# A change to a kernel

A Trainium2 kernel in Tile for eight cores. Each change is traced through the code before it is run; then its result is given, and at the end why.

## The inputs

From the reference program:

~~~python
D_MODEL = 1024
BATCH = 1
SEQ = 256
DEPTH = 1
HEAD_DIM = 64
N_DIFF_HEADS = D_MODEL // HEAD_DIM // 2
DIFF_QK_DIM = HEAD_DIM // 2
N_DIL_HEADS = D_MODEL // HEAD_DIM // 2
N_HEADS_TOTAL = N_DIFF_HEADS + N_DIL_HEADS
MIX_WIDTH = N_HEADS_TOTAL * HEAD_DIM
DIL_PATTERNS = ((128, 1), (512, 4), (2048, 16))
Q_BLOCK = 128
N_EXPERTS = 32
TOP_K = 4
D_FF = D_MODEL
SWIGLU_LIMIT = 7.0
SWIGLU_ALPHA = 1.702
MOE_BLOCK = 256
NORM_EPS = 1e-5
DIFF_Q_COLS = N_DIFF_HEADS * 2 * DIFF_QK_DIM
DIFF_K_COLS = N_DIFF_HEADS * 2 * DIFF_QK_DIM
DIFF_V_COLS = N_DIFF_HEADS * HEAD_DIM
DIL_Q_COLS = N_DIL_HEADS * HEAD_DIM
DIL_K_COLS = N_DIL_HEADS * HEAD_DIM
DIL_V_COLS = N_DIL_HEADS * HEAD_DIM
IN_COLS = DIFF_Q_COLS + DIFF_K_COLS + DIFF_V_COLS + DIL_Q_COLS + DIL_K_COLS + DIL_V_COLS
kernel_name = "hybrid_diffattn_dilated_moe_block"
_drawn_inputs = setup_float32
def setup_float32(seed: int = 0) -> dict:
    key = jax.random.key(0)
    ks = jax.random.split(key, 18)
    f32 = jnp.float32
    nrm = lambda k, shape, scale: jax.random.normal(k, shape, f32) * scale
    return {
        "x": nrm(ks[0], (BATCH, SEQ, D_MODEL), 1.0),
        "attn_norm_w": 1.0 + nrm(ks[1], (DEPTH, D_MODEL), 0.02),
        "w_in": nrm(ks[2], (DEPTH, D_MODEL, IN_COLS), D_MODEL ** -0.5),
        "diff_lambda_q1": nrm(ks[3], (DEPTH, DIFF_QK_DIM), 0.1),
        "diff_lambda_k1": nrm(ks[4], (DEPTH, DIFF_QK_DIM), 0.1),
        "diff_lambda_q2": nrm(ks[5], (DEPTH, DIFF_QK_DIM), 0.1),
        "diff_lambda_k2": nrm(ks[6], (DEPTH, DIFF_QK_DIM), 0.1),
        "diff_subln_w": 1.0 + nrm(ks[7], (DEPTH, HEAD_DIM), 0.02),
        "w_out": nrm(ks[8], (DEPTH, MIX_WIDTH, D_MODEL), MIX_WIDTH ** -0.5),
        "ffn_norm_w": 1.0 + nrm(ks[9], (DEPTH, D_MODEL), 0.02),
        "router_w": nrm(ks[10], (DEPTH, D_MODEL, N_EXPERTS), D_MODEL ** -0.5),
        "router_b": nrm(ks[11], (DEPTH, N_EXPERTS), 0.01),
        "w_gate_up": nrm(ks[12], (DEPTH, N_EXPERTS, D_MODEL, 2 * D_FF), D_MODEL ** -0.5),
        "b_gate_up": nrm(ks[13], (DEPTH, N_EXPERTS, 2 * D_FF), 0.01),
        "w_down": nrm(ks[14], (DEPTH, N_EXPERTS, D_FF, D_MODEL), D_FF ** -0.5),
        "b_down": nrm(ks[15], (DEPTH, N_EXPERTS, D_MODEL), 0.01),
        "final_norm_w": 1.0 + nrm(ks[16], (D_MODEL,), 0.02),
    }
def setup_float32(seed=0):
    import zlib
    import numpy as np
    out = dict(_drawn_inputs(seed))
    spreads = {}
    factors = {'b_gate_up': 8.0, 'b_down': 8.0, 'final_norm_w': 2.858}
    for name, (base, spread) in spreads.items():
        noise = np.random.default_rng([zlib.crc32(name.encode()), seed]).standard_normal(out[name].shape)
        drawn = base * np.exp(spread * noise) if base else spread * noise
        out[name] = __import__('jax').numpy.asarray(drawn.astype(out[name].dtype))
    for name, factor in factors.items():
        out[name] = (out[name] * factor).astype(out[name].dtype)
    return out
def setup_inputs():
    return {k: jnp.asarray(v).astype(jnp.bfloat16) for k, v in setup_float32(0).items()}
~~~

## The kernel

This version passes the check below.

~~~python
import math
import ml_dtypes
import numpy as np
import concourse.bass as bass
import concourse.tile as tile
from concourse import mybir
F32 = mybir.dt.float32
BF16 = mybir.dt.bfloat16
F16 = mybir.dt.float16
ACT = mybir.ActivationFunctionType
ALU = mybir.AluOpType
AX = mybir.AxisListType
ENG = mybir.EngineType
FB_ENG = (ENG.PE, ENG.DVE, ENG.Activation, ENG.Pool, ENG.SP)
SYNC_DEP = mybir.DependencyInfo(mybir.DependencyClass.Sync, mybir.DependencyReason.DATA)
CORES = ("core_a", "core_b", "hbm")
D = 1024
T = 256
NE_LOC = 4
SLOTS = 64
XTRA = T - SLOTS
NBUF = 15
PIECES = ((0, 512), (512, 768), (768, 1024))
LATE = 6
OWN = ((0, 64), (512, 32), (768, 32))
EPS = 1e-5
LIMIT = 7.0
ALPHA = 1.702
NEG = -1e30
LAM_INIT = 0.8 - 0.6 * math.exp(0.0)
def input_shard_spec():
    return {
        "w_out": (None, None, CORES),
        "router_w": (None, CORES, None),
        "w_gate_up": (None, CORES, None, None),
        "b_gate_up": (None, CORES, None),
        "w_down": (None, CORES, None, None),
        "b_down": (None, CORES, None),
    }
def _tables():
    q = np.arange(128)[:, None]
    slopes = 2.0 ** (-8.0 * np.arange(1, 17) / 16)
    bias = np.zeros((8, 128, 512), np.float32)
    d = q + 128 - np.arange(256)[None, :]
    ok = d >= 0
    m = (ok & (d <= 128)).astype(np.float64) + (ok & (d % 4 == 0)) + (ok & (d % 16 == 0))
    lnm = np.log(np.maximum(m, 1))
    for c in range(8):
        bias[c, :, 0:256] = np.where(ok, -slopes[2 * c] * d, NEG)
        bias[c, :, 256:512] = np.where(m > 0, -slopes[2 * c + 1] * d + lnm, NEG)
    tri = (np.arange(128)[:, None] < np.arange(128)[None, :]).astype(np.float32)
    iota = np.broadcast_to(np.arange(2 * SLOTS) % SLOTS - 256.0, (128, 2 * SLOTS))
    cb = np.concatenate([np.eye(128), tri, iota], axis=1).astype(ml_dtypes.bfloat16)
    cb2 = np.broadcast_to(np.arange(SLOTS, T) - 256.0, (128, XTRA)).astype(ml_dtypes.bfloat16)
    return cb, bias, cb2
def kernel(tc, ins, outs):
    nc = tc.nc
    out = outs[0]
    cb_np, bias_np, cb2_np = _tables()
    cb_d = nc.inline_tensor(cb_np, name="c_bf")
    cb2_d = nc.inline_tensor(np.ascontiguousarray(cb2_np), name="c_slots")
    bias_d = nc.inline_tensor(bias_np, name="c_bias")
    ms = tc.manual_schedule(engines={ENG.PE, ENG.DVE, ENG.Activation, ENG.Pool})
    ms.__enter__()
    pid_sp = nc.sync.partition_id()
    pid_pool = nc.gpsimd.partition_id()
    pid_dve = nc.vector.partition_id()
    from contextlib import ExitStack
    with ExitStack() as st:
        P = st.enter_context(tc.sbuf_pool(name="persist", bufs=1))
        W = st.enter_context(tc.sbuf_pool(name="weights", bufs=NBUF))
        mixall = P.tile([128, 8, 256], F16, name="mixall")
        lgall = P.tile([128, 8, 66], F32, name="lgall")
        x2all = P.tile([128, 8, 2, 128], BF16, name="x2all")
        recv = [P.tile([128, 8, 2 * w], BF16, name=f"recv{n}") for n, (_, w) in enumerate(OWN)]
        every = [P.tile([128, 8, 2 * w], BF16, name=f"every{n}") for n, (_, w) in enumerate(OWN[:2])]
        every.append(P.tile([128, 8, 38], F32, name="every2"))
        cc = st.enter_context(tc.collective(
            replica_groups=[list(range(8))],
            shared_outs=[mixall[:], lgall[:], x2all[:], *(t[:] for t in recv), *(t[:] for t in every)],
            sems=9,
        ))
        cb = P.tile([128, 256 + 2 * SLOTS], BF16, name="cb")
        ones = P.tile([128, 256], BF16, name="ones")
        half = P.tile([128, 2], F32, name="half")
        vec = P.tile([32, 128], BF16, name="vec")
        vecT = P.tile([128, 32], F32, name="vecT")
        bias = P.tile([128, 512], F32, name="bias")
        rw = P.tile([128, 32], BF16, name="rw")
        rb = P.tile([128, 32], BF16, name="rb")
        fnw = P.tile([128, 128], BF16, name="fnw")
        bgu = P.tile([128, 2048], BF16, name="bgu")
        bd = P.tile([128, 1024], BF16, name="bd")
        zeros = P.tile([128, 128], BF16, name="zeros")
        ident8 = P.tile([128, 128], BF16, name="ident8")
        epst = P.tile([128, 1], F32, name="epst")
        ident = cb[:, 0:128]
        tri = cb[:, 128:256]
        iota = cb[:, 256:256 + 2 * SLOTS]
        def rsqrt_mean(dst, tmp, ssum, n):
            nc.vector.tensor_scalar(tmp, ssum, 1.0 / n, EPS, ALU.mult, ALU.add)
            nc.gpsimd.tensor_tensor(dst, tmp, half[:, 0:dst.shape[1]], ALU.pow)
        with tc.sbuf_pool(name="phase_a", bufs=1) as A, tc.psum_pool(name="psum_a", bufs=8) as PA:
            x = [A.tile([128, D], BF16, name=f"x{i}") for i in range(2)]
            wi = A.tile([128, 8, 6, 64], BF16, name="wi")
            wo = A.tile([128, 8, 128], BF16, name="wo")
            onesf = A.tile([32, 128], F32, name="onesf")
            identh = A.tile([128, 128], F16, name="identh")
            colscale = A.tile([128, 1], F32, name="colscale")
            xsrc = ins["x"][0].rearrange("(i p) d -> i p d", p=128)
            nc.vector.memset(vec[:], 1.0)
            nc.sync.dma_start(out=x[0][:], in_=xsrc[0])
            nc.scalar.dma_start(out=x[1][:], in_=xsrc[1])
            nc.scalar.dma_start(out=cb[:], in_=cb_d[:, :])
            nc.scalar.dma_start(out=vec[0:8, :], in_=ins["attn_norm_w"][0].rearrange("(k p) -> k p", p=128))
            nc.scalar.dma_start(out=vec[8:16, :], in_=ins["ffn_norm_w"][0].rearrange("(k p) -> k p", p=128))
            wsrc = ins["w_in"][0].rearrange("(k p) (s e) -> p k s e", p=128, s=6)
            wdma = []
            for n, s in ((2, 1), (3, 4), (0, 0), (1, 3), (4, 2), (5, 5)):
                wdma.append(nc.sync.dma_start(out=wi[:, :, n, :], in_=wsrc[:, :, s, bass.ds(pid_sp * 64, 64)]))
            nc.gpsimd.dma_start(out=vec[16:17, 0:64], in_=ins["diff_subln_w"][:, :])
            for n, nm in enumerate(("q1", "k1", "q2", "k2")):
                nc.gpsimd.dma_start(out=vec[18 + n:19 + n, 0:32], in_=ins[f"diff_lambda_{nm}"][:, :])
            nc.gpsimd.dma_start(out=vec[17:18, :], in_=ins["ffn_norm_w"][:, bass.ds(pid_pool * 128, 128)])
            dmas = [wdma[0], wdma[1], wdma[3]]
            def load_chunk(src, kk, nm, pieces):
                t = W.tile([128, 4096], BF16, name=nm, tag="w")
                v = t[:].rearrange("p (k n) -> p k n", k=kk)
                for (a, b) in pieces:
                    d = nc.sync.dma_start(out=v[:, a:b], in_=src[:, a:b])
                    tc.add_manual_dep(d.ins, dmas[-3].ins.name, SYNC_DEP, reason="stream pacing")
                    dmas.append(d)
                return v
            wg, wd = {}, {}
            def load_gate_up(j):
                gsrc = ins["w_gate_up"][0, j].rearrange("(c k p) n -> c p k n", p=128, k=2)
                wg[j] = [load_chunk(gsrc[c], 2, f"wg{j}_{c}", ((0, 1), (1, 2))) for c in range(4)]
            def load_down(j):
                src = ins["w_down"][0, j].rearrange("(k p) n -> p k n", p=128)
                if j < NE_LOC - 1:
                    wd[j] = [load_chunk(src[:, 4 * c:4 * c + 4], 4, f"wd{j}_{c}", ((0, 2), (2, 4))) for c in range(2)]
                else:
                    t = W.tile([128, 4096], BF16, name=f"wd{j}_p1", tag="w")
                    t2 = W.tile([128, 4096], BF16, name=f"wd{j}_p23", tag="w")
                    v = [t[:], t2[:, 0:2048], t2[:, 2048:4096]]
                    wd[j] = []
                    for n, (a, b) in enumerate(PIECES):
                        vv = v[n].rearrange("p (k n) -> p k n", k=8)
                        wd[j].append(vv)
                        for ka, kb in (((0, 4), (4, 8)) if n < 2 else ((0, LATE), (LATE, 8))):
                            d = nc.sync.dma_start(out=vv[:, ka:kb, :], in_=src[:, ka:kb, a:b])
                            tc.add_manual_dep(d.ins, dmas[-3].ins.name, SYNC_DEP, reason="stream pacing")
                            dmas.append(d)
            for j in range(NE_LOC):
                load_gate_up(j)
                if j == NE_LOC - 1:
                    load_down(j - 1)
                if j != NE_LOC - 2:
                    load_down(j)
            nc.vector.memset(onesf[:], 1.0)
            nc.vector.memset(ones[:], 1.0)
            nc.vector.memset(half[:], -0.5)
            nc.vector.memset(colscale[:], 1.0)
            ssq = A.tile([128, 2], F32, name="ssq")
            mx = A.tile([128, 2], F32, name="mx")
            rx = A.tile([128, 2], F32, name="rx")
            sqs = [A.tile([128, D], BF16, name=f"sqs{i}") for i in range(2)]
            nc.vector.scalar_tensor_tensor(sqs[0][:], x[0][:], 1.0, x[0][:], ALU.mult, ALU.mult, accum_out=ssq[:, 0:1])
            nc.scalar.activation(sqs[1][:], x[1][:], ACT.Square, accum_out=ssq[:, 1:2])
            nc.vector.tensor_copy(identh[:], ident)
            nc.vector.tensor_scalar(ident8[:], ident, 0.125, None, ALU.mult)
            nc.vector.memset(epst[:], EPS)
            nc.vector.memset(zeros[:], 0.0)
            rsqrt_mean(rx[:], mx[:], ssq[:], D)
            nc.gpsimd.dma_start(out=bias[:], in_=bias_d[bass.ds(pid_pool, 1), :, :].rearrange("o p f -> p (o f)"))
            xs = A.tile([128, 2, 128], BF16, name="xs")
            xn = [A.tile([128, D], F16, name=f"xn{i}") for i in range(2)]
            xT = A.tile([128, 8, 256], F16, name="xT")
            for i in range(2):
                nc.vector.tensor_scalar(xn[i][:], x[i][:], rx[:, i:i + 1], None, ALU.mult)
                nc.gpsimd.tensor_copy(xs[:, i, :], x[i][:, bass.ds(pid_pool * 128, 128)])
            nc.gpsimd.dma_start(out=wo[0:64, :, :], in_=ins["w_out"][0, 0:512, :].rearrange("(h r) n -> r h n", h=8))
            nc.gpsimd.dma_start(out=wo[64:128, :, :], in_=ins["w_out"][0, 512:1024, :].rearrange("(h r) n -> r h n", h=8))
            nc.gpsimd.dma_start(out=rw[:], in_=ins["router_w"][0])
            nc.gpsimd.dma_start(out=rb[:], in_=ins["router_b"][0].partition_broadcast(128))
            pv = PA.tile([128, 32], BF16, name="pv", tag="ps")
            px = [PA.tile([128, 8, 128], F16, name=f"px{i}", tag="ps") for i in range(2)]
            for i in range(2):
                for k in range(8):
                    nc.tensor.transpose(px[i][:, k, :], xn[i][:, 128 * k:128 * k + 128], identh[:])
                if i == 0:
                    nc.tensor.transpose(pv[:], vec[:], ident[0:32, 0:32])
                    nc.vector.tensor_copy(vecT[:], pv[:])
            for i in range(2):
                nc.vector.tensor_mul(xT[:, 0:5, 128 * i:128 * i + 128], px[i][:, 0:5, :], vecT[:, 0:5].unsqueeze(2).to_broadcast([128, 5, 128]))
                for k in range(5, 8):
                    nc.scalar.activation(xT[:, k, 128 * i:128 * i + 128], px[i][:, k, :], ACT.Copy, scale=vecT[:, k:k + 1])
            lam = A.tile([128, 2], F32, name="lam")
            lprod = A.tile([32, 2], F32, name="lprod")
            neglam = A.tile([128, 1], F32, name="neglam")
            lrow = vecT[0:32, 18:22].rearrange("p (a b) -> p a b", b=2)
            plam = PA.tile([128, 2], F32, name="plam", tag="ps")
            nc.vector.tensor_mul(lprod[:], lrow[:, :, 0], lrow[:, :, 1])
            nc.vector.tensor_scalar(colscale[0:64, :], vecT[0:64, 16:17], 1.0 - LAM_INIT, None, ALU.mult)
            pq = PA.tile([128, 256], F32, name="pq", tag="ps")
            pk = PA.tile([128, 256], F32, name="pk", tag="ps")
            qT = A.tile([128, 256], F16, name="qT")
            kT = A.tile([128, 256], F16, name="kT")
            for (dst, s) in ((pk, 2), (pq, 0)):
                for k in range(8):
                    nc.tensor.matmul(dst[:], lhsT=wi[:, k, s:s + 2, :].rearrange("p a b -> p (a b)"), rhs=xT[:, k, :], start=(k == 0), stop=(k == 7))
            nc.tensor.matmul(plam[:], lhsT=onesf[:], rhs=lprod[:], start=True, stop=True)
            nc.vector.tensor_copy(kT[:], pk[:])
            nc.scalar.activation(lam[:], plam[:], ACT.Exp)
            nc.vector.tensor_copy(qT[:, 128:256], pq[:, 128:256])
            nc.scalar.copy(qT[:, 0:128], pq[:, 0:128])
            mixT = A.tile([128, 256], F16, name="mixT")
            mixT_ps = PA.tile([128, 256], F16, name="mixT_ps", tag="ps")
            tt, ee, ss, pds, pTs, mixs = [], [], [], [], [], []
            for i in range(2):
                nk = 128 * (i + 1)
                tt.append(A.tile([128, 3, nk], F32, name=f"t{i}"))
                ee.append(A.tile([128, 3, nk], F16, name=f"e{i}"))
                ss.append(A.tile([128, 16], F32, name=f"stat{i}"))
                pds.append(A.tile([128, nk], F16, name=f"pd{i}"))
                pTs.append(A.tile([128, 2, nk], F16, name=f"pT{i}"))
                mixs.append(A.tile([128, 2, 64], F16, name=f"mix{i}"))
            boff = {0: 128, 1: 0}
            V = A.tile([128, 2, 128], F16, name="V")
            for i in (1, 0):
                nk = 128 * (i + 1)
                t = tt[i]
                psd = [PA.tile([128, nk], F32, name=f"sd{i}{m}", tag="ps") for m in range(2)]
                psl = PA.tile([128, nk], F32, name=f"sl{i}", tag="ps")
                for m in range(2):
                    nc.tensor.matmul(psd[m][:], lhsT=qT[32 * m:32 * m + 32, 128 * i:128 * i + 128], rhs=kT[32 * m:32 * m + 32, 0:nk], start=True, stop=True)
                nc.tensor.matmul(psl[:], lhsT=qT[64:128, 128 * i:128 * i + 128], rhs=kT[64:128, 0:nk], start=True, stop=True)
                for m in range(2):
                    nc.vector.scalar_tensor_tensor(t[:, m, :], psd[m][:], 32 ** -0.5, bias[:, boff[i]:256], ALU.mult, ALU.add)
                nc.vector.scalar_tensor_tensor(t[:, 2, :], psl[:], 0.125, bias[:, 256 + boff[i]:512], ALU.mult, ALU.add)
                nc.vector.tensor_reduce(out=ss[i][:, 0:3], in_=t[:], op=ALU.max, axis=AX.X, negate=True)
            for i in range(2):
                pvv = PA.tile([128, 128], F32, name=f"pvv{i}", tag="ps")
                for k in range(8):
                    nc.tensor.matmul(pvv[:], lhsT=xT[:, k, 128 * i:128 * i + 128], rhs=wi[:, k, 4:6, :].rearrange("p a b -> p (a b)"), start=(k == 0), stop=(k == 7))
                nc.vector.tensor_copy(V[:, i, :], pvv[:])
            nc.vector.scalar_tensor_tensor(neglam[:], lam[:, 1:2], -LAM_INIT, lam[:, 0:1], ALU.add, ALU.subtract)
            for i in (1, 0):
                for m in range(3):
                    nc.scalar.activation(ee[i][:, m, :], tt[i][:, m, :], ACT.Exp, bias=ss[i][:, m:m + 1], accum_out=ss[i][:, 3 + m:4 + m])
            for i in (1, 0):
                e, stat = ee[i], ss[i]
                nc.vector.reciprocal(stat[:, 6:7], stat[:, 4:5])
                nc.vector.tensor_scalar(stat[:, 8:9], stat[:, 6:7], stat[:, 3:4], neglam[:], ALU.mult, ALU.mult)
                nc.vector.scalar_tensor_tensor(pds[i][:], e[:, 1, :], stat[:, 8:9], e[:, 0, :], ALU.mult, ALU.add)
                nc.vector.tensor_scalar(stat[:, 9:10], stat[:, 3:4], stat[:, 3:4], EPS, ALU.mult, ALU.mult)
                nc.vector.reciprocal(stat[:, 7:8], stat[:, 5:6])
            Us = []
            for i in (1, 0):
                nk = 128 * (i + 1)
                pT = pTs[i]
                pps = [PA.tile([128, nk], F16, name=f"pp{i}{g}", tag="ps") for g in range(2)]
                U = PA.tile([128, 2, 64], F32, name=f"U{i}", tag="ps")
                Us.append(U)
                for g, s in ((0, pds[i][:]), (1, ee[i][:, 2, :])):
                    for b in range(i + 1):
                        nc.tensor.transpose(pps[g][:, 128 * b:128 * b + 128], s[:, 128 * b:128 * b + 128], identh[:])
                nc.vector.tensor_copy(pT[:, 0, :], pps[0][:])
                nc.scalar.copy(pT[:, 1, :], pps[1][:])
                for g in (0, 1):
                    for b in range(i + 1):
                        nc.tensor.matmul(U[:, g, :], lhsT=pT[:, g, 128 * b:128 * b + 128], rhs=V[:, b, 64 * g:64 * g + 64], start=(b == 0), stop=(b == i))
            for i in (1, 0):
                U, stat, mix = Us[1 - i], ss[i], mixs[i]
                scr = A.tile([128, 64], F32, name=f"scr{i}")
                nc.scalar.activation(scr[:], U[:, 0, :], ACT.Square, accum_out=stat[:, 10:11])
                nc.vector.scalar_tensor_tensor(stat[:, 11:12], stat[:, 10:11], 1.0 / 64, stat[:, 9:10], ALU.mult, ALU.add)
                nc.gpsimd.tensor_tensor(stat[:, 12:13], stat[:, 11:12], half[:, 0:1], ALU.pow)
                nc.scalar.activation(mix[:, 1, :], U[:, 1, :], ACT.Copy, scale=stat[:, 7:8])
            for i in (1, 0):
                U, stat, mix = Us[1 - i], ss[i], mixs[i]
                nc.vector.tensor_scalar(mix[:, 0, :], U[:, 0, :], stat[:, 12:13], None, ALU.mult)
                nc.tensor.transpose(mixT_ps[:, 128 * i:128 * i + 128], mix[:].rearrange("p g d -> p (g d)"), identh[:])
            nc.vector.tensor_scalar(mixT[:], mixT_ps[:], colscale[:], None, ALU.mult)
            rwf = A.tile([128, 32], F32, name="rwf")
            nc.vector.tensor_scalar(rwf[:], rw[:], vecT[:, 17:18], None, ALU.mult)
            inc = cc.remote_dma_broadcast_einops(mixall[:], mixT[:], remote_sem=cc.sems[0], repeat="R p f -> S p R f")
            cc.wait_inc(cc.sems[0], inc, acquire=[mixall[:]])
            nc.gpsimd.dma_start(out=bgu[0:128:32, :], in_=ins["b_gate_up"][0])
            nc.gpsimd.dma_start(out=bd[0:128:32, :], in_=ins["b_down"][0])
            fo = 0
            for base, w in OWN:
                nc.gpsimd.dma_start(out=fnw[:, fo:fo + w], in_=ins["final_norm_w"][bass.ds(pid_pool * w + base, w)].partition_broadcast(128))
                fo += w
            po = PA.tile([128, 256], F32, name="po", tag="ps")
            for k in range(8):
                nc.tensor.matmul(po[:], lhsT=wo[:, k, :], rhs=mixall[:, k, :], start=(k == 0), stop=False)
            for i in range(2):
                nc.tensor.matmul(po[:, 128 * i:128 * i + 128], lhsT=xs[:, i, :], rhs=ident, start=False, stop=(i == 1))
            x2T = A.tile([128, 256], F32, name="x2T")
            nc.vector.tensor_copy(x2T[:, 0:128], po[:, 0:128])
            nc.scalar.copy(x2T[:, 128:256], po[:, 128:256])
            x2b = A.tile([128, 2, 128], BF16, name="x2b")
            lgp = A.tile([128, 2, 33], F32, name="lgp")
            pts = []
            for i in range(2):
                pt = PA.tile([128, 128], F32, name=f"pt{i}", tag="ps")
                pts.append(pt)
                for k in range(8):
                    nc.tensor.matmul(pt[:], lhsT=mixall[:, k, 128 * i:128 * i + 128], rhs=wo[:, k, :], start=(k == 0), stop=False)
                nc.tensor.matmul(pt[:], lhsT=ident, rhs=xs[:, i, :], start=False, stop=True)
            pl = PA.tile([128, 2, 32], F32, name="pl", tag="ps")
            for i in range(2):
                nc.tensor.matmul(pl[:, i, :], lhsT=x2T[:, 128 * i:128 * i + 128], rhs=rwf[:], start=True, stop=True)
            for i in range(2):
                scr2 = A.tile([128, 128], BF16, name=f"scr2{i}")
                nc.scalar.activation(scr2[:], pts[i][:], ACT.Square, accum_out=lgp[:, i, 32:33])
                nc.vector.tensor_copy(x2b[:, i, :], pts[i][:])
            nc.vector.tensor_copy(lgp[:, :, 0:32], pl[:])
            inc = cc.remote_dma_broadcast_einops(lgall[:], lgp[:].rearrange("p i n -> p (i n)"), remote_sem=cc.sems[1], repeat="R p f -> S p R f")
            inc2 = cc.remote_dma_broadcast_einops(x2all[:].rearrange("p r i d -> p r (i d)"), x2b[:].rearrange("p i d -> p (i d)"), remote_sem=cc.sems[2], repeat="R p f -> S p R f")
            cc.wait_inc(cc.sems[1], inc, acquire=[lgall[:]])
        M = st.enter_context(tc.sbuf_pool(name="moe", bufs=1))
        PY = st.enter_context(tc.psum_pool(name="psum_y", bufs=1))
        PM = st.enter_context(tc.psum_pool(name="psum_m", bufs=3))
        lg = M.tile([128, 66], F32, name="lg")
        nc.vector.tensor_reduce(out=lg[:], in_=lgall[:].rearrange("p r f -> p f r"), op=ALU.add, axis=AX.X)
        lg3 = lg[:].rearrange("p (i n) -> p i n", i=2)
        r2 = M.tile([128, 2], F32, name="r2")
        mr = M.tile([128, 2], F32, name="mr")
        rsqrt_mean(r2[:], mr[:], lg3[:, :, 32], D)
        logit = M.tile([128, 2, 32], F32, name="logit")
        m8 = M.tile([128, 2, 8], F32, name="m8")
        negm = M.tile([128, 2], F32, name="negm")
        ex = M.tile([128, 2, 32], F32, name="ex")
        ge = M.tile([128, 2, 32], F32, name="ge")
        gs = M.tile([128, 2], F32, name="gs")
        rgs = M.tile([128, 2], F32, name="rgs")
        for i in range(2):
            nc.vector.scalar_tensor_tensor(logit[:, i, :], lg3[:, i, 0:32], r2[:, i:i + 1], rb[:], ALU.mult, ALU.add)
            nc.vector.max(out=m8[:, i, :], in_=logit[:, i, :])
        ml = M.tile([128, 2, 4], BF16, name="ml")
        lo = M.tile([128, 2, 4], F32, name="lo")
        nc.vector.tensor_copy(lo[:], logit[:, :, bass.ds(pid_dve * 4, 4)])
        nc.vector.tensor_tensor(ml[:], lo[:], m8[:, :, 3:4].to_broadcast([128, 2, 4]), ALU.is_ge)
        pp = PM.tile([128, 2, 4], F32, name="ppos", tag="ps")
        nc.tensor.matmul(pp[:, 0, :], lhsT=tri, rhs=ml[:, 0, :], start=True, stop=True)
        nc.tensor.matmul(pp[:, 1, :], lhsT=ones[:, 0:128], rhs=ml[:, 0, :], start=True, stop=False)
        nc.tensor.matmul(pp[:, 1, :], lhsT=tri, rhs=ml[:, 1, :], start=False, stop=True)
        cnt = PM.tile([128, 4], F32, name="cnt", tag="ps")
        nc.tensor.matmul(cnt[:], lhsT=ones[:, 0:128], rhs=ml[:, 0, :], start=True, stop=False)
        nc.tensor.matmul(cnt[:], lhsT=ones[:, 0:128], rhs=ml[:, 1, :], start=False, stop=True)
        nc.vector.tensor_scalar(negm[:], m8[:, :, 0], -1.0, None, ALU.mult)
        posm = M.tile([128, 2, 4], F32, name="posm")
        nc.vector.scalar_tensor_tensor(posm[:], ml[:], -256.0, pp[:], ALU.mult, ALU.add)
        selr = M.tile([128, 2, 4 * SLOTS], BF16, name="selr")
        selg = M.tile([128, 2, 4, 2 * SLOTS], BF16, name="selg")
        for i in range(2):
            for j in range(4):
                nc.vector.tensor_scalar(selr[:, i, SLOTS * j:SLOTS * j + SLOTS], iota[:, 0:SLOTS], posm[:, i, j:j + 1], r2[:, i:i + 1], ALU.is_equal, ALU.mult)
        for i in range(2):
            nc.scalar.activation(ex[:, i, :], logit[:, i, :], ACT.Exp, bias=negm[:, i:i + 1])
        for i in range(2):
            nc.vector.scalar_tensor_tensor(ge[:, i, :], logit[:, i, :], m8[:, i, 3:4], ex[:, i, :], ALU.is_ge, ALU.mult, accum_out=gs[:, i:i + 1])
        nc.vector.reciprocal(rgs[:], gs[:])
        gl = M.tile([128, 2, 4], F32, name="gl")
        nc.vector.tensor_tensor(gl[:], ge[:, :, bass.ds(pid_dve * 4, 4)], rgs[:].unsqueeze(2).to_broadcast([128, 2, 4]), ALU.mult)
        cmax = M.tile([128, 1], F32, name="cmax")
        cint = M.tile([128, 5], mybir.dt.int32, name="cint")
        nc.vector.tensor_reduce(out=cmax[:], in_=cnt[:], op=ALU.max, axis=AX.X)
        nc.vector.tensor_copy(cint[:, 0:1], cmax[:])
        nc.vector.tensor_copy(cint[:, 1:5], cnt[:])
        cc.wait_inc(cc.sems[2], inc2, acquire=[x2all[:]])
        xg = M.tile([128, 8, 4 * SLOTS], BF16, name="xg")
        for k in range(8):
            pg = PM.tile([128, 4 * SLOTS], F32, name=f"pg{k}", tag="ps")
            for i in range(2):
                nc.tensor.matmul(pg[:], lhsT=x2all[:, k, i, :], rhs=selr[:, i, :], start=(i == 0), stop=(i == 1))
            if k % 2 == 0:
                nc.vector.tensor_scalar(xg[:, k, :], pg[:], vecT[:, 8 + k:9 + k], None, ALU.mult)
            else:
                nc.scalar.activation(xg[:, k, :], pg[:], ACT.Copy, scale=vecT[:, 8 + k:9 + k])
        yA = [PY.tile([128, 512], F32, name=f"yA{i}") for i in range(2)]
        yC = PY.tile([128, 2, 256], F32, name="yC")
        yD = [PY.tile([128, 512], F32, name=f"yD{i}") for i in range(2)]
        ydst = lambda i: ((yA[i][:], 0, 0), (yC[:, i, :], 1, 0), (yD[i][:, 0:256], 1, 256))
        for i in range(2):
            for dst, a, b, s in ((yA[i][:], 0, 4, True), (yC[:, i, :], 4, 6, i == 0), (yD[i][:, 0:256], 6, 8, True)):
                nc.tensor.matmul(dst, lhsT=ident8[:], rhs=x2all[:, a:b, i, :], start=s, stop=False, skip_group_check=True)
        for j in range(4):
            for i in range(2):
                nc.vector.tensor_scalar(selg[:, i, j, :], iota, posm[:, i, j:j + 1], gl[:, i, j:j + 1], ALU.is_equal, ALU.mult)
        ppt = PM.tile([2 * SLOTS, 4, 256], BF16, name="ppt", tag="ps")
        for j in range(4):
            for i in range(2):
                nc.tensor.transpose(ppt[:, j, 128 * i:128 * i + 128], selg[:, i, j, :], ident)
        PT = M.tile([2 * SLOTS, 4, 256], BF16, name="PT")
        nc.vector.tensor_copy(PT[:, 0:2], ppt[:, 0:2])
        nc.scalar.copy(PT[:, 2:4], ppt[:, 2:4])
        yb = [M.tile([128, 8, 2, w], BF16, name=f"yb{n}") for n, (_, w) in enumerate(OWN)]
        fl = lambda t: t[:].rearrange("p f s -> p (f s)")
        acts = {}
        def keep_clock(n):
            for _ in range(n):
                nc.tensor.matmul(yD[0][:, 256:512], lhsT=zeros[:], rhs=x2all[:, 0, :, :], start=False, stop=False, skip_group_check=True)
        def gate_up_bias(j):
            b0 = 32 * j
            pgu = [PM.tile([128, 8, SLOTS], F32, name=f"pgu{j}{h}", tag="ps") for h in range(2)]
            for h in range(2):
                for f in range(8):
                    col = 1024 * h + 128 * f
                    nc.tensor.matmul(pgu[h][:, f, :], lhsT=bgu[b0:b0 + 1, col:col + 128], rhs=ones[b0:b0 + 1, 0:SLOTS], start=(f == 0), stop=False, skip_group_check=True)
            return pgu
        def gate_up(j, fill=0, pgu=None):
            pgu = pgu or gate_up_bias(j)
            for c in range(4):
                for h in range(2):
                    for f in range(8):
                        col = 1024 * h + 128 * f
                        for k in (2 * c, 2 * c + 1):
                            nc.tensor.matmul(pgu[h][:, f, :], lhsT=wg[j][c][:, k % 2, col:col + 128], rhs=xg[:, k, SLOTS * j:SLOTS * j + SLOTS], start=False, stop=(k == 7), skip_group_check=True)
                keep_clock(fill)
            g = M.tile([128, 8 * SLOTS], F32, name=f"g{j}", tag="g")
            u = M.tile([128, 8 * SLOTS], F32, name=f"u{j}", tag="u")
            sg = M.tile([128, 8 * SLOTS], F32, name=f"sg{j}", tag="sg")
            act = acts[j] = M.tile([128, 8, SLOTS], BF16, name=f"act{j}")
            nc.vector.tensor_scalar(g[:], fl(pgu[0]), LIMIT, None, ALU.min)
            nc.scalar.activation(sg[:], g[:], ACT.Sigmoid, scale=ALPHA)
            nc.vector.tensor_scalar(u[:], fl(pgu[1]), LIMIT, -LIMIT, ALU.min, ALU.max)
            nc.vector.scalar_tensor_tensor(u[:], u[:], 1.0, g[:], ALU.add, ALU.mult)
            nc.vector.tensor_mul(fl(act), u[:], sg[:])
            if j == NE_LOC - 1:
                acts["sg"] = sg
        def down(j, fill=0):
            b0 = 32 * j
            dn = M.tile([2 * SLOTS, 512], BF16, name=f"dn{j}", tag="dn")
            pdn = PM.tile([2 * SLOTS, 512], F32, name=f"pdn{j}", tag="ps")
            for h in range(2):
                nc.tensor.matmul(pdn[64 * h:64 * h + 64, :], lhsT=ones[b0:b0 + 1, 0:SLOTS], rhs=bd[b0:b0 + 1, 512 * h:512 * h + 512], start=True, stop=False, skip_group_check=True)
            for f in range(8):
                for h in range(2):
                    nc.tensor.matmul(pdn[64 * h:64 * h + 64, :], lhsT=acts[j][:, f, :], rhs=wd[j][f // 4][:, f % 4, 512 * h:512 * h + 512], start=False, stop=(f == 7), skip_group_check=True)
                if f % 2:
                    keep_clock(fill)
            nc.vector.tensor_copy(dn[:], pdn[:])
            def scatter():
                for i in range(2):
                    for dst, h, o in ydst(i):
                        nc.tensor.matmul(dst, lhsT=PT[64 * h:64 * h + 64, j, 128 * i:128 * i + 128], rhs=dn[64 * h:64 * h + 64, o:o + dst.shape[-1]],
                                         start=False, stop=False, skip_group_check=True)
            return scatter
        def overflow():
            io = FB.tile([128, XTRA], BF16, name="io")
            nc.gpsimd.dma_start(out=io[:], in_=cb2_d[:, :])
            groups = ((0, 128), (128, XTRA))
            ov = PM.tile([128, 2, 256], F32, name="ov", tag="ps")
            with tc.For_i(0, NE_LOC) as jv:
                cj = nc.values_load(cint[0:1, bass.ds(jv + 1, 1)], engines=FB_ENG, min_val=0, max_val=T)
                with tc.If(cj > SLOTS, label="expert"):
                    js = bass.ds(jv, 1)
                    sr = FB.tile([128, 2, XTRA], BF16, name="sr")
                    xo = FB.tile([128, 8, XTRA], BF16, name="xo")
                    PO = FB.tile([128, 2, 256], BF16, name="PO")
                    ao = FB.tile([128, 8, XTRA], BF16, name="ao")
                    bgo = FB.tile([1, 2048], BF16, name="bgo")
                    bdo = FB.tile([1, 1024], BF16, name="bdo")
                    pj = FB.tile([128, 2], F32, name="pj")
                    gj = FB.tile([128, 2], F32, name="gj")
                    nc.gpsimd.dma_start(out=bgo[:], in_=ins["b_gate_up"][0, js, :])
                    nc.gpsimd.dma_start(out=bdo[:], in_=ins["b_down"][0, js, :])
                    nc.vector.tensor_copy(pj[:].unsqueeze(2), posm[:, :, js])
                    nc.vector.tensor_copy(gj[:].unsqueeze(2), gl[:, :, js])
                    for i in range(2):
                        nc.vector.tensor_scalar(sr[:, i, :], io[:], pj[:, i:i + 1], r2[:, i:i + 1], ALU.is_equal, ALU.mult)
                    for k in range(8):
                        po_ = ov[:, k % 2, 0:XTRA]
                        for i in range(2):
                            nc.tensor.matmul(po_, lhsT=x2all[:, k, i, :], rhs=sr[:, i, :], start=(i == 0), stop=(i == 1))
                        nc.vector.tensor_scalar(xo[:, k, :], po_, vecT[:, 8 + k:9 + k], None, ALU.mult)
                    sq = sr
                    for i in range(2):
                        nc.vector.tensor_scalar(sq[:, i, :], io[:], pj[:, i:i + 1], gj[:, i:i + 1], ALU.is_equal, ALU.mult)
                    for g_, (a, b) in enumerate(groups):
                        for i in range(2):
                            nc.tensor.matmul(ov[0:b - a, g_, 128 * i:128 * i + 128], lhsT=sq[:, i, a:b], rhs=ident, start=True, stop=True)
                        nc.vector.tensor_copy(PO[0:b - a, g_, :], ov[0:b - a, g_, :])
                    gsrc = ins["w_gate_up"][0, js].rearrange("o (k p) n -> p (o k) n", p=128)
                    with tc.For_i(0, 8) as fv:
                        wt = FB.tile([128, 8, 2, 128], BF16, name="wtg", tag="wt")
                        gu = ov[:, :, 0:XTRA]
                        for h in range(2):
                            nc.gpsimd.dma_start(out=wt[:, :, h, :], in_=gsrc[:, :, bass.ds(fv * 128 + 1024 * h, 128)])
                        for h in range(2):
                            nc.tensor.matmul(gu[:, h, :], lhsT=bgo[:, bass.ds(fv * 128 + 1024 * h, 128)], rhs=ones[0:1, 0:XTRA], start=True, stop=False)
                            for k in range(8):
                                nc.tensor.matmul(gu[:, h, :], lhsT=wt[:, k, h, :], rhs=xo[:, k, :], start=False, stop=(k == 7))
                        g_ = FB.tile([128, XTRA], F32, name="go")
                        u_ = FB.tile([128, XTRA], F32, name="uo")
                        s_ = FB.tile([128, XTRA], F32, name="so")
                        nc.vector.tensor_scalar(g_[:], gu[:, 0, :], LIMIT, None, ALU.min)
                        nc.scalar.activation(s_[:], g_[:], ACT.Sigmoid, scale=ALPHA)
                        nc.vector.tensor_scalar(u_[:], gu[:, 1, :], LIMIT, -LIMIT, ALU.min, ALU.max)
                        nc.vector.scalar_tensor_tensor(u_[:], u_[:], 1.0, g_[:], ALU.add, ALU.mult)
                        nc.vector.tensor_mul(ao[:, bass.ds(fv, 1), :], u_[:].unsqueeze(1), s_[:].unsqueeze(1))
                    dsrc = ins["w_down"][0, js].rearrange("o (k p) c -> p (o k) c", p=128)
                    do = FB.tile([128, 2, 1024], BF16, name="do")
                    with tc.For_i(0, 4) as nv:
                        wt = FB.tile([128, 8, 256], BF16, name="wto", tag="wt")
                        nc.gpsimd.dma_start(out=wt[:], in_=dsrc[:, :, bass.ds(nv * 256, 256)])
                        for g_, (a, b) in enumerate(groups):
                            pd_ = ov[:, g_, :]
                            nc.tensor.matmul(pd_[0:b - a, :], lhsT=ones[0:1, 0:b - a], rhs=bdo[:, bass.ds(nv * 256, 256)], start=True, stop=False)
                            for f in range(8):
                                nc.tensor.matmul(pd_[0:b - a, :], lhsT=ao[:, f, a:b], rhs=wt[:, f, :], start=False, stop=(f == 7))
                            nc.vector.tensor_copy(do[0:b - a, g_, bass.ds(nv * 256, 256)], pd_[0:b - a, :])
                    for g_, (a, b) in enumerate(groups):
                        for i in range(2):
                            for dst, c0, c1 in ((yA[i][:], 0, 512), (yC[:, i, :], 512, 768), (yD[i][:, 0:256], 768, 1024)):
                                nc.tensor.matmul(dst, lhsT=PO[0:b - a, g_, 128 * i:128 * i + 128], rhs=do[0:b - a, g_, c0:c1], start=False, stop=False, skip_group_check=True)
        FB = st.enter_context(tc.sbuf_pool(name="overflow", bufs=1))
        gate_up(0)
        gate_up(1)
        sc = down(0)
        gate_up(2, 1)
        sc()
        sc = down(1)
        pgu3 = gate_up_bias(3)
        count = nc.values_load(cint[0:1, 0:1], engines=FB_ENG, min_val=0, max_val=T)
        with tc.If(count > SLOTS, label="overflow"):
            overflow()
        gate_up(3, 2, pgu3)
        sc()
        warm = M.tile([128, 1], F32, name="warm")
        nc.scalar.activation(warm[:], acts["sg"][:, 0:1], ACT.Sqrt)
        sc = down(2, 3)
        last = NE_LOC - 1
        b0 = 32 * last
        dns, pdns = [], []
        for n, (a, b) in enumerate(PIECES):
            dns.append(M.tile([2 * SLOTS, b - a], BF16, name=f"dnp{n}"))
        def piece_bias(n):
            a, b = PIECES[n]
            pdns.append(PM.tile([2 * SLOTS, b - a], F32, name=f"pdnp{n}", tag="ps"))
            nc.tensor.matmul(pdns[n][0:64, :], lhsT=ones[b0:b0 + 1, 0:SLOTS], rhs=bd[b0:b0 + 1, a:b], start=True, stop=False, skip_group_check=True)
        def piece_mm(n, fs):
            for f in fs:
                h = f % 2
                nc.tensor.matmul(pdns[n][64 * h:64 * h + 64, :], lhsT=acts[last][:, f, :], rhs=wd[last][n][:, f, :], start=(f == 1), stop=(f >= 6), skip_group_check=True)
        def piece_scatter(n):
            for i in range(2):
                nc.tensor.matmul(ydst(i)[n][0], lhsT=PT[:, last, 128 * i:128 * i + 128], rhs=dns[n][:], start=False, stop=True, skip_group_check=True)
        def send(n):
            return cc.remote_dma_broadcast_einops(recv[n][:], yb[n][:].rearrange("p s i d -> p s (i d)"), remote_sem=cc.sems[3 + n], rearrange="R p S f -> S p R f")
        psa = PM.tile([SLOTS, 8 - LATE, 128], BF16, name="psa", tag="ps")
        asl = M.tile([SLOTS, 8 - LATE, 128], BF16, name="asl")
        sact = M.tile([128, 8 - LATE, 256], BF16, name="sact")
        for f in range(LATE, 8):
            nc.tensor.transpose(psa[:, f - LATE, :], acts[last][:, f, :], ident)
        nc.vector.tensor_copy(asl[:], psa[:])
        piece_bias(0)
        piece_mm(0, range(4))
        pss = PM.tile([128, 8 - LATE, 256], F32, name="pss", tag="ps")
        for f in range(8 - LATE):
            nc.tensor.matmul(pss[:, f, :], lhsT=asl[:, f, :], rhs=PT[0:SLOTS, last, :], start=True, stop=True)
        nc.scalar.copy(sact[:], pss[:])
        keep_clock(2)
        sc()
        piece_mm(0, range(4, 8))
        nc.scalar.copy(dns[0][:], pdns[0][:])
        piece_bias(1)
        piece_bias(2)
        piece_mm(1, range(8))
        piece_scatter(0)
        nc.vector.tensor_copy(dns[1][:], pdns[1][:])
        nc.vector.tensor_copy(yb[0][:, :, 0, :], yA[0][:].rearrange("p (s d) -> p s d", d=64))
        nc.scalar.copy(yb[0][:, :, 1, :], yA[1][:].rearrange("p (s d) -> p s d", d=64))
        incs = [send(0)]
        piece_scatter(1)
        keep_clock(1)
        nc.scalar.copy(yb[1][:].rearrange("p s i d -> p i s d"), yC[:].rearrange("p i (s d) -> p i s d", d=32))
        incs.append(send(1))
        piece_mm(2, range(LATE))
        nc.vector.tensor_copy(dns[2][:], pdns[2][:])
        for i in range(2):
            for f in range(LATE, 8):
                nc.tensor.matmul(yD[i][:, 0:256], lhsT=sact[:, f - LATE, 128 * i:128 * i + 128], rhs=wd[last][2][:, f, :], start=False, stop=False, skip_group_check=True)
        piece_scatter(2)
        nc.vector.tensor_copy(yb[2][:, :, 0, :], yD[0][:, 0:256].rearrange("p (s d) -> p s d", d=32))
        nc.scalar.copy(yb[2][:, :, 1, :], yD[1][:, 0:256].rearrange("p (s d) -> p s d", d=32))
        incs.append(send(2))
        keep_clock(2)
        msg = [M.tile([128, 2, w], BF16, name=f"msg{n}") for n, (_, w) in enumerate(OWN[:2])]
        msgB = M.tile([128, 38], F32, name="msgB")
        pf = [PM.tile([128, 2, w], F32, name=f"pf{n}", tag="ps") for n, (_, w) in enumerate(OWN)]
        scr = [M.tile([128, 2, w], BF16, name=f"scrf{n}") for n, (_, w) in enumerate(OWN)]
        def total(n):
            cc.wait_inc(cc.sems[3 + n], incs[n], acquire=[recv[n][:]])
            for r in range(8):
                nc.tensor.matmul(pf[n][:].rearrange("p i d -> p (i d)"), lhsT=ident, rhs=recv[n][:, r, :], start=(r == 0), stop=(r == 7))
        fo = 0
        for n in range(2):
            w = OWN[n][1]
            total(n)
            nc.vector.tensor_mul(msg[n][:], pf[n][:], fnw[:, fo:fo + w].unsqueeze(1).to_broadcast([128, 2, w]))
            incs.append(cc.remote_dma_broadcast_einops(every[n][:], msg[n][:].rearrange("p i d -> p (i d)"), remote_sem=cc.sems[6 + n], repeat="R p f -> S p R f"))
            for i in range(2):
                nc.scalar.activation(scr[n][:, i, :], pf[n][:, i, :], ACT.Square, accum_out=msgB[:, 32 + 2 * n + i:33 + 2 * n + i])
            fo += w
        total(2)
        xB = M.tile([128, 2, 32], F32, name="xB")
        nc.vector.tensor_copy(xB[:], pf[2][:])
        nc.scalar.activation(scr[2][:, 0, :], xB[:, 0, :], ACT.Square, accum_out=msgB[:, 36:37])
        nc.vector.scalar_tensor_tensor(scr[2][:, 1, :], xB[:, 1, :], 1.0, xB[:, 1, :], ALU.mult, ALU.mult, accum_out=msgB[:, 37:38])
        nc.vector.tensor_mul(msgB[:, 0:32].bitcast(BF16).rearrange("p (i d) -> p i d", i=2), xB[:], fnw[:, 96:128].unsqueeze(1).to_broadcast([128, 2, 32]))
        incs.append(cc.remote_dma_broadcast_einops(every[2][:], msgB[:], remote_sem=cc.sems[8], repeat="R p f -> S p R f"))
        for n in range(3):
            cc.wait_inc(cc.sems[6 + n], incs[3 + n], acquire=[every[n][:]])
        tot = M.tile([128, 2], F32, name="tot")
        mt = M.tile([128, 2], F32, name="mt")
        rt = M.tile([128, 2], F32, name="rt")
        nc.vector.tensor_reduce(out=tot[:], in_=every[2][:, :, 32:38].rearrange("p r (a i) -> p i r a", i=2), op=ALU.add, axis=AX.XY)
        nc.scalar.activation(mt[:], tot[:], ACT.Sqrt, bias=epst[:], scale=1.0 / D)
        nc.vector.reciprocal(rt[:], mt[:])
        odst = out[0].rearrange("(i p) d -> i p d", p=128)
        osb = M.tile([128, 2, D], BF16, name="osb")
        def scaled(n, i):
            (a, b), w = PIECES[n], OWN[n][1]
            src = every[n][:, :, w * i:w * i + w] if n < 2 else every[2][:, :, 16 * i:16 * i + 16].bitcast(BF16)
            dst = osb[:, i, a:b].rearrange("p (r d) -> p r d", r=8)
            if n < 2:
                nc.vector.tensor_scalar(dst, src, rt[:, i:i + 1], None, ALU.mult)
            else:
                nc.scalar.activation(dst, src, ACT.Copy, scale=rt[:, i:i + 1])
        for i in range(2):
            scaled(0, i)
            scaled(2, i)
            nc.sync.dma_start(out=odst[i][:, 0:512], in_=osb[:, i, 0:512])
        for i in range(2):
            scaled(1, i)
        nc.scalar.dma_start(out=out[0].rearrange("(i p) d -> p i d", p=128)[:, :, 512:1024], in_=osb[:, :, 512:1024])
        ms.__exit__(None, None, None)
~~~

## The check

Each version is built for the chip and then run in the instruction-level simulator with its race detector on. The run must end, and the outputs must be finite and agree with the reference within bounds. A version can fail by a data race, a semaphore race, a deadlock, NaN or inf, wrong values, a read of memory that it has not written, or a refusal by the build. The simulator fills memory that was never written with NaN and refuses most reads of bytes that still belong to an earlier tile. Tile gives a tile its slot at its first write; tiles of one tag take their slots in the order in which the code first writes them, while other ready work may be reordered; a deadlock over slots is found when the kernel is built.

## Change 1, to the kernel above

~~~diff
--- before.py
+++ after.py
@@ -38,28 +38,21 @@
         "b_down": (None, CORES, None),
     }
 def _tables():
-    q = np.arange(128)[:, None]
-    slopes = 2.0 ** (-8.0 * np.arange(1, 17) / 16)
-    bias = np.zeros((8, 128, 512), np.float32)
-    d = q + 128 - np.arange(256)[None, :]
+    d = np.arange(128)[:, None] + 128 - np.arange(256)[None, :]
     ok = d >= 0
     m = (ok & (d <= 128)).astype(np.float64) + (ok & (d % 4 == 0)) + (ok & (d % 16 == 0))
-    lnm = np.log(np.maximum(m, 1))
-    for c in range(8):
-        bias[c, :, 0:256] = np.where(ok, -slopes[2 * c] * d, NEG)
-        bias[c, :, 256:512] = np.where(m > 0, -slopes[2 * c + 1] * d + lnm, NEG)
-    tri = (np.arange(128)[:, None] < np.arange(128)[None, :]).astype(np.float32)
-    iota = np.broadcast_to(np.arange(2 * SLOTS) % SLOTS - 256.0, (128, 2 * SLOTS))
-    cb = np.concatenate([np.eye(128), tri, iota], axis=1).astype(ml_dtypes.bfloat16)
+    lnm = np.where(m > 0, np.log(np.maximum(m, 1)), -np.inf).astype(np.float16)
+    slopes = -(2.0 ** (-8.0 * np.arange(1, 17) / 16)).reshape(8, 1, 2)
+    slopes = np.ascontiguousarray(np.broadcast_to(slopes, (8, 128, 2)).astype(np.float32))
     cb2 = np.broadcast_to(np.arange(SLOTS, T) - 256.0, (128, XTRA)).astype(ml_dtypes.bfloat16)
-    return cb, bias, cb2
+    return lnm, slopes, np.ascontiguousarray(cb2)
 def kernel(tc, ins, outs):
     nc = tc.nc
     out = outs[0]
-    cb_np, bias_np, cb2_np = _tables()
-    cb_d = nc.inline_tensor(cb_np, name="c_bf")
-    cb2_d = nc.inline_tensor(np.ascontiguousarray(cb2_np), name="c_slots")
-    bias_d = nc.inline_tensor(bias_np, name="c_bias")
+    lnm_np, slopes_np, cb2_np = _tables()
+    lnm_d = nc.inline_tensor(lnm_np, name="c_lnm")
+    slopes_d = nc.inline_tensor(slopes_np, name="c_slopes")
+    cb2_d = nc.inline_tensor(cb2_np, name="c_slots")
     ms = tc.manual_schedule(engines={ENG.PE, ENG.DVE, ENG.Activation, ENG.Pool})
     ms.__enter__()
     pid_sp = nc.sync.partition_id()
@@ -68,6 +61,13 @@
     from contextlib import ExitStack
     with ExitStack() as st:
         P = st.enter_context(tc.sbuf_pool(name="persist", bufs=1))
+        cb = P.tile([128, 256 + 2 * SLOTS], BF16, name="cb")
+        dist = P.tile([128, 256], F32, name="dist")
+        ident = cb[:, 0:128]
+        tri = cb[:, 128:256]
+        iota = cb[:, 256:256 + 2 * SLOTS]
+        nc.gpsimd.iota(dist[:], pattern=[[-1, 256]], base=128, channel_multiplier=1, allow_small_or_imprecise_dtypes=True)
+        nc.gpsimd.iota(iota, pattern=[[0, 2], [1, SLOTS]], base=-256, channel_multiplier=0, allow_small_or_imprecise_dtypes=True)
         W = st.enter_context(tc.sbuf_pool(name="weights", bufs=NBUF))
         mixall = P.tile([128, 8, 256], F16, name="mixall")
         lgall = P.tile([128, 8, 66], F32, name="lgall")
@@ -80,12 +80,10 @@
             shared_outs=[mixall[:], lgall[:], x2all[:], *(t[:] for t in recv), *(t[:] for t in every)],
             sems=9,
         ))
-        cb = P.tile([128, 256 + 2 * SLOTS], BF16, name="cb")
         ones = P.tile([128, 256], BF16, name="ones")
         half = P.tile([128, 2], F32, name="half")
         vec = P.tile([32, 128], BF16, name="vec")
         vecT = P.tile([128, 32], F32, name="vecT")
-        bias = P.tile([128, 512], F32, name="bias")
         rw = P.tile([128, 32], BF16, name="rw")
         rb = P.tile([128, 32], BF16, name="rb")
         fnw = P.tile([128, 128], BF16, name="fnw")
@@ -94,9 +92,6 @@
         zeros = P.tile([128, 128], BF16, name="zeros")
         ident8 = P.tile([128, 128], BF16, name="ident8")
         epst = P.tile([128, 1], F32, name="epst")
-        ident = cb[:, 0:128]
-        tri = cb[:, 128:256]
-        iota = cb[:, 256:256 + 2 * SLOTS]
         def rsqrt_mean(dst, tmp, ssum, n):
             nc.vector.tensor_scalar(tmp, ssum, 1.0 / n, EPS, ALU.mult, ALU.add)
             nc.gpsimd.tensor_tensor(dst, tmp, half[:, 0:dst.shape[1]], ALU.pow)
@@ -107,11 +102,14 @@
             onesf = A.tile([32, 128], F32, name="onesf")
             identh = A.tile([128, 128], F16, name="identh")
             colscale = A.tile([128, 1], F32, name="colscale")
+            bias = A.tile([128, 512], F32, name="bias")
+            lnm = A.tile([128, 256], F16, name="lnm")
+            slopes = A.tile([128, 2], F32, name="slopes")
             xsrc = ins["x"][0].rearrange("(i p) d -> i p d", p=128)
             nc.vector.memset(vec[:], 1.0)
             nc.sync.dma_start(out=x[0][:], in_=xsrc[0])
             nc.scalar.dma_start(out=x[1][:], in_=xsrc[1])
-            nc.scalar.dma_start(out=cb[:], in_=cb_d[:, :])
+            nc.scalar.dma_start(out=lnm[:], in_=lnm_d[:, :])
             nc.scalar.dma_start(out=vec[0:8, :], in_=ins["attn_norm_w"][0].rearrange("(k p) -> k p", p=128))
             nc.scalar.dma_start(out=vec[8:16, :], in_=ins["ffn_norm_w"][0].rearrange("(k p) -> k p", p=128))
             wsrc = ins["w_in"][0].rearrange("(k p) (s e) -> p k s e", p=128, s=6)
@@ -121,6 +119,7 @@
             nc.gpsimd.dma_start(out=vec[16:17, 0:64], in_=ins["diff_subln_w"][:, :])
             for n, nm in enumerate(("q1", "k1", "q2", "k2")):
                 nc.gpsimd.dma_start(out=vec[18 + n:19 + n, 0:32], in_=ins[f"diff_lambda_{nm}"][:, :])
+            nc.gpsimd.dma_start(out=slopes[:], in_=slopes_d[bass.ds(pid_pool, 1), :, :].rearrange("o p f -> p (o f)"))
             nc.gpsimd.dma_start(out=vec[17:18, :], in_=ins["ffn_norm_w"][:, bass.ds(pid_pool * 128, 128)])
             dmas = [wdma[0], wdma[1], wdma[3]]
             def load_chunk(src, kk, nm, pieces):
@@ -161,6 +160,8 @@
             nc.vector.memset(ones[:], 1.0)
             nc.vector.memset(half[:], -0.5)
             nc.vector.memset(colscale[:], 1.0)
+            nc.vector.tensor_scalar(ident, dist[:, 128:256], 0.0, None, ALU.is_equal)
+            nc.vector.tensor_scalar(tri, dist[:, 128:256], 0.0, None, ALU.is_lt)
             ssq = A.tile([128, 2], F32, name="ssq")
             mx = A.tile([128, 2], F32, name="mx")
             rx = A.tile([128, 2], F32, name="rx")
@@ -172,7 +173,9 @@
             nc.vector.memset(epst[:], EPS)
             nc.vector.memset(zeros[:], 0.0)
             rsqrt_mean(rx[:], mx[:], ssq[:], D)
-            nc.gpsimd.dma_start(out=bias[:], in_=bias_d[bass.ds(pid_pool, 1), :, :].rearrange("o p f -> p (o f)"))
+            nc.vector.tensor_scalar(bias[:, 0:256], dist[:], 0.0, NEG, ALU.is_lt, ALU.mult)
+            nc.vector.scalar_tensor_tensor(bias[:, 0:256], dist[:], slopes[:, 0:1], bias[:, 0:256], ALU.mult, ALU.add)
+            nc.vector.scalar_tensor_tensor(bias[:, 256:512], dist[:], slopes[:, 1:2], lnm[:], ALU.mult, ALU.add)
             xs = A.tile([128, 2, 128], BF16, name="xs")
             xn = [A.tile([128, D], F16, name=f"xn{i}") for i in range(2)]
             xT = A.tile([128, 8, 256], F16, name="xT")
@@ -588,7 +591,6 @@
         nc.vector.tensor_copy(yb[2][:, :, 0, :], yD[0][:, 0:256].rearrange("p (s d) -> p s d", d=32))
         nc.scalar.copy(yb[2][:, :, 1, :], yD[1][:, 0:256].rearrange("p (s d) -> p s d", d=32))
         incs.append(send(2))
-        keep_clock(2)
         msg = [M.tile([128, 2, w], BF16, name=f"msg{n}") for n, (_, w) in enumerate(OWN[:2])]
         msgB = M.tile([128, 38], F32, name="msgB")
         pf = [PM.tile([128, 2, w], F32, name=f"pf{n}", tag="ps") for n, (_, w) in enumerate(OWN)]
~~~

### Trace

1. Hunks in order.
 - `_tables` returns `lnm` (fp16 [128,256], with -inf), `slopes` (fp32 [8,128,2]) and `cb2`. The `cb` and `bias` tables go.
 - `cb` (768 B) moves up in `P`, `dist` (1024 B) is new there, and two Pool `iota` writes precede the collective.
 - `bias` (2048 B) moves from `P` to `A`. `lnm` (512 B) and `slopes` (8 B) join `A`.
 - The scalar-queue load of `cb` becomes a load of `lnm`. A Pool-queue load of `slopes` appears.
 - DVE builds `ident`, `tri` and both halves of `bias`. The Pool DMA of `bias` goes.
 - `keep_clock(2)` after `send(2)` goes (bank of `yD[0]`).

2. Does `dist` hold the old d? Base 128, multiplier 1 per partition, step -1: d = 128 + p - c. At p=0, c=0 it is 128. At p=0, c=255 it is -127. At p=127, c=0 it is 255. The old expression `q + 128 - arange(256)` gives the same three values, and fp32 is exact here.

3. Does the second iota equal the old row? Pattern `[[0, 2], [1, SLOTS]]` from -256 gives -256..-193, then again -256..-193: 2×64 = 128 elements, the width of `iota = cb[:, 256:384]`. The old row was `arange(128) % 64 - 256`. BF16 has eight significant bits, so all integers of magnitude up to 256 are exact. Both writes go to SBUF from GPSIMD, which the Trainium skill names as the engine for iota; its PSUM prohibition is not touched.

4. `ident` and `tri` read `dist[:, 128:256]`, which is p - c. `is_equal` 0 gives the eye. `is_lt` 0 gives p < c, the old `tri`. First readers: `nc.vector.tensor_copy(identh[:], ident)` and the `ident8` multiply come later on DVE, and the PE transposes later still. All 384 columns of `cb` are written: 0:128 and 128:256 by DVE, 256:384 by Pool. Pool-to-DVE and DVE-to-PE are plain tile accesses that Tile orders with semaphores, so no column is read under NaN fill.

5. First half of `bias`. `(dist < 0) * NEG` gives -1e30 where d < 0 and a zero elsewhere. Then `dist * slopes[:, 0:1] + bias`. Host slopes carry the minus sign: reshaped (8,1,2), entry [c,·,0] is -slopes[2c] and [c,·,1] is -slopes[2c+1], as before. For d = -127 the product is a small positive number lost beside -1e30. In-place reading uses the same pattern element for element, so no partial overlap exists. DVE to DVE through `bias` is a read after write that the DRAIN alone does not make safe; both accesses are of one tile, and Tile inserts the wait.

6. Second half: `dist * slopes[:, 1:2] + lnm`. For d=0, m=3, ln 3 rounded to fp16 errs by under 5e-4, harmless in an exponent beside fp16 operands elsewhere. For m=0 the entry is -inf. Question: does -inf become NaN? The product is finite, so the sum is -inf. Then `psl*0.125 + bias` is finite plus -inf, again -inf; there is no 0·inf.

7. Row maximum: for i=1, `boff` 0, row p has c = 128 + p with d=0; for i=0, `boff` 128, columns 128..255 hold d = p - c', again with c' = p. Every row thus has a finite entry, and `negate=True` gives a finite bias. No row computes -inf minus -inf.

8. `ACT.Exp` with x' = -inf + finite = -inf: the Trainium skill's ScalarE page lists exp's special results, with -Inf giving 0. `ee[i][:, 2, :]` holds zeros there, `accum_out` is a sum of at least one 1, and its reciprocal is finite. The later transposes carry only finite `ee` and `pds`. The infinity ends at this activation. Whether the simulator objects to an intermediate infinity is not shown; the stated check asks that outputs be finite, though a stricter guard would catch exactly the read of `lnm`.

9. Are `lnm` and `slopes` there before use? `lnm` is loaded whole on the scalar queue; `slopes` by the Pool queue from `slopes_d[bass.ds(pid_pool, 1), :, :]`, shape [1,128,2] to [128,2]. Both fill their whole tiles, and Tile waits on their DMAs. The new scalars are `[P,1]` fp32, all SBUF inputs start at partition 0, and no Vector instruction straddles quadrants.

10. Can the order in the queues hang? Pool: iotas, DMAs ending with `slopes` and `vec[17:18]`, then `pow`. DVE: sums, `rsqrt_mean`'s multiply, then the `bias` trio, then `xn`, which needs `rx`. The `slopes` DMA precedes `pow`, and up to it Pool's queue needs from DVE only `nc.vector.memset(vec[:])`, which comes ahead of the sums, so there is no cycle. The removed `bias` DMA carried only waits for its own tile.

11. Are instructions before `tc.collective` a hazard? They write `cb` and `dist`, neither in `shared_outs`, so no remote write lands there. Addresses shift identically on all eight cores, since every core runs one program. The lines inside `tc.collective` are not printed.

12. Space: during phase A, `P` loses 2048 and gains 1024 B, and `A` gains about 2568 B, a net 1.5 KiB. `W` is 15×8192 = 122880 B, `P` about 28 KiB, `A` about 43 KiB: near 192 KiB against about 208. In the later phase `P` is 1 KiB smaller.

13. Removed `keep_clock(2)`: it added zero products into `yD[0][:, 256:512]`, columns nobody reads. `yb[2]` has its own copies and `send(2)` reads `yb[2]`, so no wait that protects a reader leaves with it. The `pf` tiles still take `ps` slots in code order.

14. Weighing: constants, ordering, space and operands close. The riskiest new access is the `lnm` read that brings -inf into `bias` and `t`; it closes at the `ACT.Exp` over `tt[i]`, where each row's finite maximum makes the masked entries zero. The remaining doubt is a guard against any infinity on the way, which would give E at that read. The forecast is a pass.

Verdict before the run: it passes the check (chance of passing: 64 in 100).

### Result

The version produced NaN or inf.

~~~text
concourse.bass_interp.WorkerFailure: Worker process crashed during simulation: 1 (exit code 1), 2 (exit code 1), 3 (exit code 1), 4 (exit code 1), 5 (exit code 1), 6 (exit code 1), 7 (exit code 1), 8 (exit code 1)
Worker 1 raised bass_rust.NonfiniteError: c_lnm has 14272 nonfinite elements, 43.5546875%
(The other workers' errors are in this exception's `raised`, and on stderr.)
~~~

## Trying a fix

The message names the inline table `c_lnm`, made from `lnm_np`: 14272 of its 128 × 256 = 32768 elements, 43.5546875%, are not finite. In `_tables` exactly the entries with `m > 0` false become `-np.inf`. Recounted, d < 0 gives the sum of 127 - p over 128 rows, 8128. d > 128 and not a multiple of 4 gives 8128 - 1984 = 6144. Together they are 14272, so the host constant itself is refused. Worker 1's error is the one printed. The line that change 1 introduced with `-np.inf` set it off. A repair that keeps the mask in the fp16 table has to make it finite, and `ACT.Exp` must still turn it into zero. `NEG` would overflow fp16 to -inf, while -60000.0 is exact there. The table is the place, because the refused values lie in it; `slopes`, `cb2` and the first half of `bias` are finite.

~~~diff
--- before.py
+++ after.py
@@ -42,5 +42,5 @@
     ok = d >= 0
     m = (ok & (d <= 128)).astype(np.float64) + (ok & (d % 4 == 0)) + (ok & (d % 16 == 0))
-    lnm = np.where(m > 0, np.log(np.maximum(m, 1)), -np.inf).astype(np.float16)
+    lnm = np.where(m > 0, np.log(np.maximum(m, 1)), -60000.0).astype(np.float16)
     slopes = -(2.0 ** (-8.0 * np.arange(1, 17) / 16)).reshape(8, 1, 2)
     slopes = np.ascontiguousarray(np.broadcast_to(slopes, (8, 128, 2)).astype(np.float32))
~~~

All 32768 elements are now finite. A masked entry stays near -60000 after the slope and score terms, each row has a finite entry at d = 0, and exp of the difference is zero. Shapes, bytes and order are unchanged. The first fault may have hidden another one in the `iota` writes before the collective or in the values; rounding `lnm` to fp16 errs by under 5e-4. These risks look small, so a pass is expected. Chance of passing: 87 in 100.

The patched version passed the check.

The run confirms that a finite table lets the change pass in the simulator; the patched version was not run on a chip. It takes the refused infinities out of the table and keeps every part of the change, with no added instruction or wait. Because exp gives zero for a masked entry with either mask value, it only quiets the check and mends no result that a chip would get wrong. It gives up margin: the second half of `bias` masks at about -60000 where the kernel before had -1e30, enough while scores stay far below that.

## Why change 1 failed

The rule that decides is the check's "NaN or inf", and the run shows that it covers a constant handed to `nc.inline_tensor` that the kernel loads, whatever the later arithmetic makes of it. The message gives neither the instruction nor the moment of the test.

Before the change, `np.where(m > 0, -slopes[2 * c + 1] * d + lnm, NEG)` masked with a finite fp32 number, which protected these lines.

On a chip only the checker objects: every row has a finite entry at `d` = 0 and so a finite maximum, and the Trainium skill's ScalarE page gives exp of -Inf as 0. This was not run.

The trace in hindsight. Step 8 went wrong. It followed -inf correctly to zero, then set the objection aside: "the stated check asks that outputs be finite, though a stricter guard would catch exactly the read of `lnm`."

That reads only half the check. The same text lists "NaN or inf" as a failure on its own, apart from the demand that the outputs be finite. The infinity stands in a printed host line and goes into a table that the kernel loads, so it was there on every schedule.

Step 14 repeated the mistake by ranking this as a remaining doubt.

Steps 6 and 7, that no NaN arises and each row keeps a finite maximum, agree with the code. The sums of step 12 recount to about 190 KiB, consistent with its estimate. The patched version passed with every other part of the change in place, so the first fault hid no other that the check reports.

To carry over. When a change puts an infinity or a NaN into a constant that the kernel loads, such as `-np.inf` as a mask value, check whether the checker accepts it there, not only whether the arithmetic ends finite.
